# A change to a kernel

A Trainium2 kernel in raw Bass. Each change is traced through the code before it is run; then its result is given, and at the end why.

## The inputs

From the reference program:

~~~python
D_MODEL = 1024
BATCH = 1
SEQ = 1024
DEPTH = 1
N_MIXERS = 2
MLSTM_HEADS = 4
MLSTM_DK = 128
MLSTM_DV = D_MODEL // MLSTM_HEADS
MLSTM_CHUNK = 128
QK_WIDTH = MLSTM_HEADS * MLSTM_DK
V_WIDTH = MLSTM_HEADS * MLSTM_DV
N_GATE_COLS = 4 * MLSTM_HEADS
MLSTM_IN_WIDTH = 2 * QK_WIDTH + 2 * V_WIDTH + N_GATE_COLS
FORGET_BIAS = 3.0
POOL_WINDOWS = (2, 4, 8, 16)
POOL_GROUPS = len(POOL_WINDOWS)
POOL_GROUP_WIDTH = D_MODEL // POOL_GROUPS
D_FF = 4 * D_MODEL
PLE_DIM = 256
N_MLSTM_LAYERS = (DEPTH + N_MIXERS - 1) // N_MIXERS
N_POOL_LAYERS = DEPTH // N_MIXERS
EPS = 1e-6
RWKV_HEADS = 8
RWKV_HEAD_DIM = 64
RWKV_WIDTH = RWKV_HEADS * RWKV_HEAD_DIM
DECAY_LORA = 64
ICLR_LORA = 64
GN_EPS = 64e-5
ATT_HEADS = 8
ATT_HEAD_DIM = 64
ATT_WIDTH = ATT_HEADS * ATT_HEAD_DIM
KV_LATENT = 128
IDX_HEADS = 8
IDX_HEAD_DIM = 64
TOPK_MAX = 256
Q_BLOCK = 128
NUM_BUCKETS = 32
MAX_DISTANCE = 128
NORM_EPS = 1e-6
N_SHIFT = 3 * RWKV_WIDTH + DECAY_LORA + ICLR_LORA
N_IN = sum(COL_SIZES)
def setup_inputs(seed=0):
    out = dict(first_inputs(seed))
    for name, value in second_inputs(seed + 1).items():
        if name != "x":
            out[name + "_2"] = value
    return out
def setup_inputs(seed=0):
    import zlib
    import numpy as np
    out = dict(_drawn_inputs(seed))
    spreads = {}
    factors = {'norm_ple': 8.0,
     'ple_gate_b': 8.0,
     'ada_b_2': 5.023,
     'norm_g_2': 4.541,
     'w2_2': 5.173,
     'a0_2': 2.76,
     'k_k_2': 74.681,
     'k_a_2': 3.061,
     'lnx_g_2': 58.431,
     'lnx_b_2': 200.0,
     'kv_norm_g_2': 8.0,
     'w_uk_2': 4.048,
     'rel_bias_2': 23.42}
    for name, (base, spread) in spreads.items():
        noise = np.random.default_rng([zlib.crc32(name.encode()), seed]).standard_normal(out[name].shape)
        drawn = base * np.exp(spread * noise) if base else spread * noise
        out[name] = __import__('jax').numpy.asarray(drawn.astype(out[name].dtype))
    for name, factor in factors.items():
        out[name] = (out[name] * factor).astype(out[name].dtype)
    return out
~~~

## The kernel

This version passes the check below. Parts that the changes do not touch are left out, as marked.

~~~python
import numpy as np
import concourse.bass as bass
from concourse import mybir
from concourse.alu_op_type import AluOpType as ALU
F32 = mybir.dt.float32
F32R = mybir.dt.float32r
ACT = mybir.ActivationFunctionType
AX = mybir.AxisListType.X
P = 128
T = 1024
D = 1024
HALF = 512
KT = D // P
EPS = 1e-6
MH = 4
DV = D // MH
L = 128
# ... lines 18 to 22 left out
RP = 4
RL = 64
LEVELS = 6
# ... lines 26 to 33 left out
LOWEST = -3.0e38
PARAMS = [("norm_mix", 8), ("norm_mlp", 8), ("norm_ple", 8), ("norm_final", 8), ("head_norm", 8),
          ("ple_gate_b", 8), ("c", 8), ("ada_b", 24), ("norm_g", 8), ("mu", 13), ("w0", 4), ("a0", 4),
          ("k_k", 4), ("k_a", 4), ("r_k", 4), ("lnx_g", 4), ("lnx_b", 4), ("kv_norm", 1),
          ("final_g", 8), ("b_gates", 1)]
PCOL = {}
for _n, _w in PARAMS:
    PCOL[_n] = sum(w for _, w in PARAMS[:len(PCOL)])
NPARAM = sum(w for _, w in PARAMS)
CONSTS = [("ident", 128), ("ones", 128), ("head_ones", 128), ("causal", 128), ("mask_fwd", 128),
          ("mask_bwd", 128), ("mask_ra", 128), ("levels", LEVELS * RL), ("level0t", RL),
          ("eye2", RL)]
CCOL = {}
for _n, _w in CONSTS:
    CCOL[_n] = sum(w for _, w in CONSTS[:len(CCOL)])
NCONST = sum(w for _, w in CONSTS)
NDIST = 384
QK, HSUM, VT, KTOK, SPARE = 0, 8, 16, 24, 28
NH, NL = 8, 16
# ... lines 53 to 58 stand in the diff
    j = np.arange(P)[None, :]
    def put(name, a):
        c[:, CCOL[name]:CCOL[name] + a.shape[1]] = a
    put("ident", (i == j).astype(np.float32))
    put("ones", np.ones((P, P), np.float32))
    put("head_ones", (i // RL == j // RL).astype(np.float32))
    put("causal", np.where(j <= i, 0.0, FAR).astype(np.float32))
    put("mask_fwd", np.where(j >= i, 0.0, BIG).astype(np.float32))
    put("mask_bwd", np.where(j <= i, 0.0, BIG).astype(np.float32))
    il, t = i % RL, np.arange(RL)[None, :]
    put("mask_ra", np.concatenate([t >= il, t > il], axis=1).astype(np.float32))
# ... lines 70 to 76 stand in the diff
    return c
def distance_buckets():
    hot = np.zeros((32, NDIST), np.float32)
    for i in range(256):
        d = 255 - i
        if d < 16:
            b = d
        else:
            b = min(31, 16 + int(np.floor(np.log(d / 16.0) / np.log(8.0) * 16 + 1e-9)))
        hot[b, i] = 1.0
    return hot
class Steps:
    def __init__(self, eng, sem):
        self.eng, self.sem, self.n = eng, sem, 0
    def done(self, ins):
        self.n += 1
        ins.then_inc(self.sem, 1)
        self.eng.wait_ge(self.sem, self.n)
def wait_apart(eng, sem, value, passed):
# ... lines 96 to 99 left out
IN_USE = []
def new_semaphore(nc):
    def allocate(name):
        IN_USE.append(nc.alloc_semaphore(name))
# ... lines 104 to 110 left out
class Stream:
    def __init__(self, nc, m, name):
        S = new_semaphore(nc)
# ... lines 114 to 120 left out
    def loads(self, sp, weights, units, others=None):
# ... lines 122 to 135 left out
    def hi(self, act, n, s):
        act.wait_ge(self.loaded[s], (n - s) * 8 + 16)
        act.wait_ge(self.products, n * 2)
        self.nc.scalar.copy(self.m.w_hi[:, s, :], self.m.w_raw[:, s, :]).then_inc(self.hi_ready, 1)
    def his(self, act, units):
        act.wait_ge(self.loaded[0], 16)
        self.nc.scalar.copy(self.m.w_hi[:, 0, :], self.m.w_raw[:, 0, :]).then_inc(self.hi_ready, 1)
# ... lines 143 to 218 left out
class Units:
    def __init__(self, nc, m, name, halves):
        S = new_semaphore(nc)
# ... lines 222 to 230 left out
    def hi(self, act, n):
        act.wait_ge(self.loaded[n % SLOTS], 16 * (n // SLOTS + 1))
        self.nc.scalar.copy(self.m.hi4[:, n % SLOTS, :], self.m.raw4[:, n % SLOTS, :]).then_inc(self.hi_ready, 1)
# ... lines 234 to 243 left out
    def half_product(self, pe, n, bank, hf, hi, lo, taken, before, ready=None):
# ... lines 245 to 261 left out
def scan_mask(nc, m, u):
    d = SCAN_UNITS[u][0]
    mask = m.const("mask_bwd" if d else "mask_fwd").unsqueeze(1).to_broadcast([P, MH, L])
    nc.gpsimd.tensor_tensor(m.tmp[:, 4 + d, :].rearrange("p (h t) -> p h t", h=MH), m.tmp[:, d, :].rearrange("p (h t) -> p h t", h=MH),
                            mask, ALU.add).then_inc(m.masked, 1)
# ... lines 267 to 274 left out
def mlstm_front(nc, m):
    S = new_semaphore(nc)
    earlier = len(IN_USE)
# ... lines 278 to 317 left out
    with nc.Block() as block:
# ... lines 319 to 375 left out
        def _(pe):
            def turn_values(n):
                pe.wait_ge(taken, 2 * n + 2)
                for hf in range(2):
                    if n > V1:
                        pe.wait_ge(v_copied, 2 * (n - V1) + hf - 1)
                    for c in range(4):
                        last = nc.tensor.transpose(m.ps[:, 6 + hf, c * P:(c + 1) * P],
                                                   m.chunk(VSLOT + n % 4, slice(hf * HALF + c * P, hf * HALF + (c + 1) * P)), m.const("ident"))
                    last.then_inc(v_turned, 1)
            def turn_keys(c):
# ... lines 387 to 390 left out
                for h in range(MH):
                    last = nc.tensor.transpose(m.ps[:, 6 + c % 2, h * P:(h + 1) * P],
                                               m.chunk(QK + MH + h, slice(c * L, (c + 1) * L)), m.const("ident"))
                last.then_inc(k_turned, 1)
            def squares_summed(k):
                if k == 1:
                    pe.wait_ge(consts_loaded, 16)
                if 1 <= k < 3:
                    pe.wait_ge(all_added, k)
                    nc.tensor.matmul(m.ps[:, 5 + k, :], m.const("ones"), even[:, half(k - 1)], start=True, stop=True
# ... lines 401 to 409 left out
            for n in range(2, FRONT):
# ... lines 411 to 421 left out
                if n == 11:
                    pe.wait_ge(v_copied, 16)
                    pe.wait_ge(exp_ready, 4)
                    for q, r in enumerate((g, w, em)):
                        nc.tensor.transpose(m.ps[:, 6, 64 * q:64 * q + 64], r, m.const("ident")[0:64, 0:64]
                                            ).then_inc(turned, 1)
        @block.scalar
        def _(act):
# ... lines 430 to 450 left out
            for n in range(2, FRONT):
# ... lines 452 to 455 left out
                if n == 5:
                    act.wait_ge(loaded, 64)
                    step.done(nc.scalar.activation(e1, frow, ACT.Abs))
                    step.done(nc.scalar.activation(e1, e1, ACT.Exp, scale=-1.0))
# ... lines 460 to 467 left out
                if V1 <= v < K1:
                    for hf in range(2):
                        act.wait_ge(v_turned, 2 * (v - V1) + hf + 1)
                        h, part = divmod(v - V1, 2)
                        nc.scalar.copy(m.values[:, 4 * hf:4 * hf + 4, h, part * P:(part + 1) * P],
# ... lines 473 to 477 left out
                if n >= Q1:
                    c = 2 * (n - Q1) + 1
                    act.wait_ge(k_turned, c + 1)
                    nc.scalar.copy(m.ktok(c), m.ps[:, 6 + c % 2, :]).then_inc(k_copied[1], 1)
# ... lines 482 to 507 left out
        def _(dve):
# ... lines 509 to 540 left out
            for n in range(1, FRONT):
# ... lines 542 to 551 left out
                if n == 3:
# ... lines 553 to 555 left out
                    step.done(nc.vector.scalar_tensor_tensor(lf, frow, 0.0, e1, ALU.min, ALU.subtract))
                    for rs, ts, _ in dirs:
                        step.done(nc.vector.tensor_tensor_scan(b[rs, ts], lf[rs, ts], zero[rs], 0.0, ALU.add, ALU.add))
                    step.done(nc.vector.tensor_tensor(g, irow, b, ALU.subtract))
                    for rs, ts, _ in dirs:
                        step.done(nc.vector.tensor_tensor_scan(cm[rs, ts], g[rs, ts], g[rs, ts], LOWEST, ALU.max, ALU.max))
# ... lines 562 to 573 left out
                if n == 7:
                    dve.wait_ge(mprev_moved, 48)
                    nc.vector.tensor_scalar(mx, cm, mprev, None, ALU.max).then_inc(max_ready, 1)
                    step.done(nc.vector.tensor_tensor(mlast, mprev, ends[:, 0:1], ALU.max))
# ... lines 578 to 591 left out
def mlstm_scan(nc, m):
# ... lines 593 to 604 left out
    S = new_semaphore(nc)
    earlier = len(IN_USE)
# ... lines 607 to 627 left out
    with nc.Block() as block:
# ... lines 629 to 726 left out
        def _(dve):
# ... lines 728 to 754 left out
            def update_states(u, hs):
                d, c, s = units[u]
                r = scan_row(d, c)
                for h in hs:
# ... lines 759 to 762 left out
                    else:
                        ins = nc.vector.scalar_tensor_tensor(st, st, m.decay_b[:, r + h:r + h + 1], upd, ALU.mult, ALU.add)
# ... lines 765 to 800 left out
def block_one_tail(nc, m):
    S = new_semaphore(nc)
# ... lines 803 to 857 left out
    with nc.Block() as block:
        @block.sync
        def _(sp):
# ... lines 861 to 869 left out
            def after_attention_unit(i):
# ... lines 871 to 882 left out
                elif i == 10:
                    sp.wait_ge(bias_stored, 16)
                    sp.dma_start(m.d["bias_copies"], m.d["bias_rows"].unsqueeze(1).to_broadcast([AH, P, NDIST])
                                 ).then_inc(bias_stored, 16)
                elif i == 12:
                    sp.wait_ge(bias_stored, 32)
                    for h in range(AH):
                        src = m.d["bias_copies"][h]
                        sp.dma_start(m.flat(BW, 2)[:, h * 256:(h + 1) * 256],
# ... lines 892 to 919 left out
        def _(pe):
# ... lines 921 to 926 left out
            def token_sums(bank, tile):
                return nc.tensor.matmul(m.ps[:, bank, :], m.const("ones"), tile, start=True, stop=True)
            def turn_heads(f):
                for hf in range(2):
# ... lines 931 to 934 left out
                    for c in range(4):
                        last = nc.tensor.transpose(m.ps[:, 4 + q % 4, c * P:(c + 1) * P],
                                                   m.chunk(HS + 4 * hf + c, slice(f * P, (f + 1) * P)), m.const("ident"))
# ... lines 938 to 945 left out
            def ada_columns(part):
                def issue(k):
# ... lines 948 to 950 left out
                    if c < 3 * KT:
                        ins = nc.tensor.matmul(m.ps[:, 6, c:c + 1], acc[:, c * P:(c + 1) * P], m.const("ones")[:, 0:1],
# ... lines 953 to 956 left out
            def block_sum(tile, t, col):
                return nc.tensor.matmul(m.ps[:, 6, col:col + 1], tile[:, t * P:(t + 1) * P], m.const("ones")[:, 0:1],
                                        start=True, stop=True)
            def block_spread(bank, stat, t, col):
                return nc.tensor.matmul(m.ps[:, bank, t * P:(t + 1) * P], stat[:, col:col + 1].to_broadcast([P, P]),
                                        m.const("ident"), start=True, stop=True)
# ... lines 963 to 1054 left out
            def turn(bank, chunk, hf, done):
                for t in range(4):
                    last = nc.tensor.transpose(m.ps[:, bank, t * P:(t + 1) * P],
                                               m.chunk(chunk, slice(hf * HALF + t * P, hf * HALF + (t + 1) * P)), m.const("ident"))
                last.then_inc(done, 1)
# ... lines 1060 to 1070 left out
            def after_unit(i):
                hf, u = divmod(i, NA)
                if u == 2:
                    pe.wait_ge(ckv_squared, hf + 1)
                    nc.tensor.matmul(m.ps[:, 4, :], m.const("ones"), ckv_r[hf], start=True, stop=True).then_inc(ckv_summed, 1)
# ... lines 1076 to 1097 left out
        def _(act):
            def square_and_round(j, before, squared, added, done, gain):
# ... lines 1100 to 1102 left out
                nc.scalar.mul(m.rounded(NH_T + k, half(hf)), x, m.par(gain, k)).then_inc(done, 1)
# ... lines 1104 to 1106 left out
            def root(tile, ready, count, done):
                act.wait_ge(ready, count)
                nc.scalar.activation(tile, tile, ACT.Sqrt).then_inc(done, 1)
# ... lines 1110 to 1121 left out
            def rounded_heads(f):
                for hf in range(2):
                    act.wait_ge(h_gated, 2 * f + hf + 1)
                    nc.scalar.copy(m.rounded(GH_T + f, half(hf)), m.chunk(GL_T + f, half(hf))).then_inc(g_hi, 1)
# ... lines 1126 to 1185 left out
            def join_copies(hf):
                for q, tile in enumerate((S2[hf], S1[hf])):
                    act.wait_ge(j_spread, 2 * hf + q + 1)
                    nc.scalar.copy(tile, m.ps[:, 7 - q, :]).then_inc(j_copied, 1)
# ... lines 1190 to 1193 left out
            nc.scalar.copy(m.rounded(PWH, n=2), m.chunk(PW, n=2)).then_inc(p_hi, 1)
            nc.scalar.copy(m.rounded(PHI, n=2), m.chunk(PR, n=2)).then_inc(p_hi, 1)
# ... lines 1196 to 1210 left out
            for i in range(2 * NA):
# ... lines 1212 to 1227 left out
                if i == 8:
                    act.wait_ge(bias_ready, 1)
                    nc.scalar.copy(brow, m.ps[0:AH, 5, 0:NDIST]).then_inc(bias_copied, 1)
# ... lines 1231 to 1309 left out
        def _(dve):
            def rest_of_input(j, before, done, lo_done, gain):
                k, hf = divmod(j - before, 2)
                dve.wait_ge(done, 2 * k + hf + 1)
# ... lines 1314 to 1338 left out
            for n in range(W0):
# ... lines 1340 to 1351 left out
                if n in (2, 3):
                    for c in range(4 * n - 8, 4 * n - 4):
                        hc = m.chunk(HS + c).rearrange("p (h v) -> p h v", h=MH)
                        nc.vector.tensor_tensor(hc, hc, ss[:, c * MH:(c + 1) * MH].unsqueeze(2).to_broadcast([P, MH, DV]),
# ... lines 1356 to 1386 left out
            for g in range(FF_GROUPS):
# ... lines 1388 to 1398 left out
                for q in range(KT):
# ... lines 1400 to 1407 left out
                    if g == 2 and q == 3:
                        step = Steps(dve, mod_steps)
                        dve.wait_ge(ada_turned, 1)
                        step.done(nc.vector.tensor_tensor(m.mod[:], m.ps[:, 6, 0:3 * KT], m.pars("ada_b"), ALU.add))
                        step.done(nc.vector.scalar_tensor_tensor(g_join[:], m.mod[:, 8:16], 1.0, m.pars("norm_g"),
                                                                 ALU.add, ALU.mult))
                        step.done(nc.vector.tensor_tensor(g_join[:], g_join[:], m.pars("norm_final"), ALU.mult))
# ... lines 1415 to 1540 left out
def score_rows(m, b):
# ... lines 1542 to 1544 left out
    at = sum(P * (c + 1) for c in range(2, b))
    return m.flat(SCORES, 4)[:, at:at + n]
# ... lines 1547 to 1560 left out
def select_and_project(nc, m):
    S = new_semaphore(nc)
# ... lines 1563 to 1589 left out
    LONG = 14 * RL
    keep = m.flat(SCORES, 4)[:, 25 * P:25 * P + LONG]
# ... lines 1592 to 1600 left out
    with nc.Block() as block:
# ... lines 1602 to 1643 left out
        def _(pool):
# ... lines 1645 to 1651 left out
            for j in range(HALVES):
# ... lines 1653 to 1682 left out
                if p is not None:
                    pool.wait_ge(e2_ready, p + 1)
                    nc.gpsimd.tensor_tensor(R, R, X, ALU.mult).then_inc(r_ready, 1)
                    nc.gpsimd.tensor_copy(m.pl[:, p, :], X[:, RL - 1:T:RL]).then_inc(ends_ready, 1)
# ... lines 1687 to 1691 left out
        def _(pe):
# ... lines 1693 to 1701 left out
            def head_sums(done):
                for hf in range(2):
                    nc.tensor.matmul(m.ps[:, 4 + hf, :], m.const("head_ones"), X[:, half(hf)], start=True, stop=True
                                     ).then_inc(done, 1)
# ... lines 1706 to 1836 left out
        def _(dve):
# ... lines 1838 to 1854 left out
            for i, (b, h) in enumerate(index_units):
# ... lines 1856 to 1860 left out
                else:
                    dve.wait_ge(relu_used, i)
                    ins = nc.vector.scalar_tensor_tensor(acc, relus[i % NR][:, 0:n], wi, acc, ALU.mult, ALU.add)
                ins.then_inc(relu_used, 1)
                if h == AH - 1:
                    dve.wait_ge(relu_used, i + 1)
                    nc.vector.tensor_tensor(acc[:, n - P:n], acc[:, n - P:n], m.const("causal"), ALU.add).then_inc(masked, 1)
# ... lines 1868 to 1873 left out
            nc.vector.memset(keep[:, 0:LONG:RL], 0.0).then_inc(keep_ready, 1)
            nc.vector.tensor_scalar(rest_mu, m.pars("mu"), -1.0, 1.0, ALU.mult, ALU.add).then_inc(consts_ready, 1)
            nc.vector.tensor_scalar(rest_ka, m.pars("k_a"), -1.0, 1.0, ALU.mult, ALU.add).then_inc(consts_ready, 1)
            done = 0
            for b in range(2, T // P):
                x = score_rows(m, b)
                dve.wait_ge(masked, b - 1)
                for r in range(ROUNDS):
# ... lines 1882 to 1887 left out
                    if done:
                        dve.wait_ge(topk_step, done)
                    nc.vector.max(top8, x).then_inc(topk_step, 1)
                    dve.wait_ge(topk_step, done + 1)
                    nc.vector.match_replace(x, top8, x, TAKEN).then_inc(topk_step, 1)
                    done += 2
            dve.wait_ge(topk_step, done)
# ... lines 1895 to 1897 left out
def sparse_attention(nc, m):
    S = new_semaphore(nc)
# ... lines 1900 to 1907 left out
    bwin = m.flat(BW, 2).rearrange("p (h j) -> p h j", h=AH)
# ... lines 1909 to 1926 left out
    with nc.Block() as block:
# ... lines 1928 to 1941 left out
        def _(pe):
# ... lines 1943 to 1955 left out
            def turn(u):
# ... lines 1957 to 1960 left out
                for kb in range(b + 1):
                    last = nc.tensor.transpose(m.ps[:, 4 + kb // 4, (kb % 4) * P:(kb % 4 + 1) * P],
                                               s[u % 4][:, kb * P:(kb + 1) * P], m.const("ident"))
                last.then_inc(turned, 1)
            def outputs(k):
# ... lines 1966 to 1985 left out
                for q in range(2):
                    last = nc.tensor.matmul(m.ps[64 * q:64 * q + 64, pair_bank(k), P:2 * P],
                                            recip[k % 2][:, q:q + 1].to_broadcast([P, 64]), m.const("ident"), start=True, stop=True)
# ... lines 1989 to 2001 left out
        def _(act):
# ... lines 2003 to 2008 left out
            def copy_spread(k):
                act.wait_ge(o_ready, k + 1)
                if values_with(k):
                    block_of, half_of = values_with(k)
                    nc.scalar.copy(value_tile(block_of)[:, 256 * half_of:256 * half_of + 256], m.ps[:, pair_bank(k), 256:512]
# ... lines 2014 to 2016 left out
                nc.scalar.copy(spread[k % 2], m.ps[:, pair_bank(k), P:2 * P]).then_inc(spread_copied, 1)
            exp(0)
            act.wait_ge(v_made, 1)
            nc.scalar.copy(value_tile(0), m.ps[:, 6, :]).then_inc(v_taken[0], 1)
            exp(1)
            for u, (b, h) in enumerate(units):
# ... lines 2023 to 2025 left out
                nc.scalar.copy(pt[u % 4][:, 0:P * (b + 1)], m.psflat[:, 4 * HALF:4 * HALF + P * (b + 1)]).then_inc(copied, 1)
# ... lines 2027 to 2032 left out
        def _(pool):
            for b in range(NB):
# ... lines 2035 to 2041 left out
                nc.gpsimd.tensor_tensor(bsel[b % 2][:, :, 256 - w:], bwin[:, :, 256 - w:],
                                        sel[:, n - w:n].unsqueeze(1).to_broadcast([P, AH, w]), ALU.add).then_inc(biased, 1)
        @block.vector
        def _(dve):
            nc.vector.memset(sel0[:, 0:P], 0.0)
            nc.vector.tensor_scalar(sel0[:, P:2 * P], m.const("causal"), -1.0, DROP, ALU.is_lt, ALU.mult).then_inc(sel_ready, 1)
# ... lines 2048 to 2072 left out
                b, h = units[2 * k]
                dve.wait_ge(o_ready, k + 1)
                dve.wait_ge(spread_copied, k + 1)
                nc.vector.tensor_tensor(m.chunk(YB + h // 2, slice(b * P, (b + 1) * P)), m.ps[:, pair_bank(k), 0:P], spread[k % 2],
                                        ALU.mult).then_inc(y_done, 1)
            logits(0)
            logits(1)
            dve.wait_ge(v_made, 2)
            nc.vector.tensor_copy(value_tile(1), m.ps[:, 7, :]).then_inc(v_taken[1], 1)
            for u in range(N):
                if u + AHEAD < N:
                    logits(u + AHEAD)
                if u % 2:
                    invert_sums(u // 2)
                    if u >= 3:
                        scale(u // 2 - 1)
            scale(PAIRS - 1)
    for sem in m.retired:
        nc.release_semaphore(sem)
def make_finish_stream(nc, m):
# ... lines 2093 to 2098 stand in the diff
    y1, y1_masked, y1_cleared = S("inverse_y1"), S("inverse_y1_masked"), S("inverse_y1_cleared")
    q0, q1, rows_grown, cols_grown = S("inverse_q0"), S("inverse_q1"), S("inverse_rows_grown"), S("inverse_cols_grown")
    g_ready, g_copied, wt_ready, wt_copied = S("g_ready"), S("g_copied"), S("wt_ready"), S("wt_copied")
    uv_ready, uv_copied = S("uv_ready"), S("uv_copied")
    u_ready, u_added, rs_ready, rs_copied = S("u_ready"), S("u_added"), S("rs_ready"), S("rs_copied")
    y_ready, y_added = S("y_ready"), S("y_added")
    s_ready, s_added, s_scaled = S("s_ready"), S("s_added"), S("s_scaled")
    w, t = m.wflat, m.tflat
    mats_s = w[:, 2048:6144].rearrange("p (d c h a x) -> p d c h a x", d=2, c=2, h=2, a=RP)
    wt = w[:, 6144:7168].rearrange("p (d q a x) -> p d q a x", d=2, q=2, a=RP)
    uv = w[:, 7168:8192].rearrange("p (d x) -> p d x", d=2)
    inv, invt = t[:, 0:512], t[:, 512:1024]
# ... lines 2111 to 2116 stand in the diff
    def tile64(q):
        return slice(64 * q, 64 * q + 64)
    def heads(ap):
        return ap.rearrange("p (b a c) -> p b a c", a=RP, b=2)
    def hx(ap, p, hh):
        return heads(ap)[:, hh, p, :]
    def cell(p):
        return slice(p * RL, p * RL + RL)
    def keys(c, p, hh):
        return m.chunk((RB, RK)[c % 2] + p, slice(c // 2 * P + 64 * hh, c // 2 * P + 64 * hh + 64))
    def values(c, p, hh, rows=slice(None)):
        return m.chunk((RV, RA)[c % 2] + p, slice(c // 2 * P + 64 * hh, c // 2 * P + 64 * hh + 64), rows=rows)
    def all_values(c, rows):
        return m.chunk((RV, RA)[c % 2], slice(c // 2 * P, c // 2 * P + P), rows=rows, n=RP).rearrange(
            "r a (b x) -> r b a x", b=2)
    def banks(i):
        return 2 * (i % 2), 2 - 2 * (i % 2)
    def blocks(ap, l, q):
        return ap.rearrange("r (n two s) -> r n two s", two=2, s=1 << l)[:, :, q, :]
    def compact(ap, l):
        return ap.rearrange("r (n s) -> r n s", s=1 << l)
    def half_cell(p):
        return slice(32 * p, 32 * p + 32)
    def y1_bank(i, l, hh):
        return rows_bank(i, hh) if l % 2 else 3 - rows_bank(i, hh)
    def q0_bank(i, l, hh):
        return 3 - y1_bank(i, l, hh)
    def q1_bank(i, l, hh):
        return y1_bank(i, l, hh) if l < LAST else 3 - rows_bank(i, hh)
    def rows_count(i, l, hh):
        return 2 * ((LAST - 1) * i + l - 1) + hh + 1
    def cols_count(i, l, hh):
        return 2 * (LAST * i + l - 1) + hh + 1
    def rows_bank(i, hh):
        return abs(3 * (i % 2) - hh)
    def chunk_cols(c):
        return slice(RL * c, RL * c + RL)
    groups = [(p, par) for p in range(RP) for par in range(2)]
    z_loaded = [S(f"attn_z_loaded{k}") for k in range(4)]
    gb_loaded, attn_gated, attn_hi, attn_lo = S("gb_loaded"), S("attn_gated"), S("attn_hi"), S("attn_lo")
    with nc.Block() as block:
        @block.sync
        def _(sp):
# ... lines 2160 to 2166 stand in the diff
            for k in range(4, KT):
                sp.wait_ge(mats_masked, 4 * k + 2)
# ... lines 2169 to 2174 stand in the diff
            def chunk_products(i):
                for par in range(2):
                    if i:
                        pe.wait_ge([wt_copied, uv_copied][par], 2 * i)
                    cols = chunk_cols(2 * i + par)
                    for p in range(RP):
                        for q, g in enumerate((RB, RK)):
                            for hh in range(2):
                                last = nc.tensor.matmul(m.ps[tile64(par ^ q), banks(i)[par] + hh, p * P:(p + 1) * P],
                                                        m.chunk(g + p, cols, rows=tile64(hh)),
                                                        m.ra[tile64(hh), :, p, cols], start=True, stop=True)
                    last.then_inc(mats, 2)
            def turn(i):
                A, B = banks(i)
                for par in range(2):
                    pe.wait_ge(mats_masked, 4 * i + par + 1)
                    for p in range(RP):
                        for q, g in enumerate((RB, RK)):
                            last = nc.tensor.matmul(m.ps[tile64(par ^ q), A + par, p * P:(p + 1) * P],
                                                    m.chunk(g + p, chunk_cols(2 * i + par)), m.const("ident"),
                                                    start=True, stop=True)
                    last.then_inc(turned, 1)
                pe.wait_ge(mats_masked, 4 * i + 4)
                for g, at in ((RA, 0), (RV, 256)):
                    for p, par in groups:
                        for hh in range(2):
                            o = tile64(par ^ hh if g == RA else 1 - par)
                            last = nc.tensor.matmul(m.ps[o, B + hh, at + p * RL:at + (p + 1) * RL],
                                                    m.chunk(g + p, chunk_cols(2 * i + par), rows=tile64(hh)),
                                                    eye[tile64(hh)], start=True, stop=True)
                    last.then_inc(turned, 1)
            def level0(i):
                pe.wait_ge(first_cols, 4 * i + 4)
                pe.wait_ge(tok_copied, 5 * i + 2)
                for p, par in groups:
                    for hh in range(2):
                        o = tile64(par ^ hh)
                        last = nc.tensor.matmul(m.ps[tile64(par), rows_bank(i, hh), cell(p)], hx(x0, p, hh)[o], eye[o],
                                                start=True, stop=True)
# ... lines 2214 to 2221 stand in the diff
                return nc.tensor.matmul(m.ps[tile64(par), q0_bank(i, l, hh), half_cell(p)], hx(invt, p, hh)[o],
                                        blocks(hx(y1s[l], p, hh)[o], l, 0), start=True, stop=True)
            def q1_product(i, l, hh, p, par):
                o = tile64(par ^ hh)
                return nc.tensor.matmul(m.ps[o, q1_bank(i, l, hh), half_cell(p)], hx(y1s[l], p, hh)[o],
                                        blocks(hx(invt, p, hh)[o], l, 1), start=True, stop=True)
            def level(i, l):
                if l == 1:
# ... lines 2230 to 2235 stand in the diff
                if l == 1:
                    pe.wait_ge(first_rows, 2 * i + 2)
                else:
                    pe.wait_ge(rows_grown, rows_count(i, l - 1, 1))
                for p, par in groups:
                    last = y1_product(i, l, 1, p, par)
                    if l > 1:
                        before = q1_product(i, l - 1, 1, p, par)
                last.then_inc(y1, 1)
                if l > 1:
                    before.then_inc(q1, 1)
                n = 2 * (LAST * i + l - 1)
                pe.wait_ge(y1_masked, n + 1)
                if l == 1:
                    pe.wait_ge(invt_ready, i + 1)
                    pe.wait_ge(tok_copied, 5 * (i + 1))
                else:
                    pe.wait_ge(cols_grown, cols_count(i, l - 1, 0))
                if l == LAST:
                    for hh in range(2):
                        if hh:
                            pe.wait_ge(y1_masked, n + 2)
# ... lines 2258 to 2265 left out
                pe.wait_ge(y1_masked, n + 2)
# ... lines 2267 to 2273 left out
            def apply_inverse(i):
                B = banks(i)[1]
                for p, par in groups:
                    for hh in range(2):
                        k = tile64(1 - par)
                        last = nc.tensor.matmul(m.ps[tile64(par ^ hh), rows_bank(i, hh), cell(p)],
                                                mats_s[k, i % 2, par, hh, p, 64:128], values(2 * i + par, p, hh, k),
# ... lines 2281 to 2283 left out
                for p in range(RP):
                    for hh in range(2):
                        for par in range(2):
                            o = tile64(par ^ hh)
                            last = nc.tensor.matmul(m.ps[tile64(hh), B + par, p * 64:(p + 1) * 64],
                                                    hx(ra_tok, p, hh)[o], hx(invt, p, hh)[o], start=True, stop=True)
                last.then_inc(wt_ready, 2)
                pe.wait_ge(g_copied, 2 * i + 2)
                for p, par in groups:
                    for hh in range(2):
                        o = tile64(par ^ hh)
                        last = nc.tensor.matmul(m.ps[tile64(par), rows_bank(i, hh), cell(p)], hx(invt, p, hh)[o], hx(g_s, p, hh)[o],
                                                start=True, stop=True)
                last.then_inc(uv_ready, 2)
            def read_state(c):
                r = tile64(c % 2)
# ... lines 2300 to 2305 left out
                for p in range(RP):
                    for hh in range(2):
                        last = nc.tensor.matmul(m.ps[r, 4 + hh, p * 64:(p + 1) * 64], wt[tile64(hh), c // 2 % 2, c % 2, p, :],
                                                st[tile64(hh), p, :], start=True, stop=True)
# ... lines 2310 to 2312 left out
                for p in range(RP):
                    for hh in range(2):
                        last = nc.tensor.matmul(m.ps[tile64(hh), 6, p * 64:(p + 1) * 64], st[tile64(hh), p, :],
                                                m.chunk(RR + p, chunk_cols(c), rows=tile64(hh)), start=True, stop=True)
                last.then_inc(rs_ready, 1)
            def use_u(c):
                pe.wait_ge(u_added, c + 1)
                for p in range(RP):
                    for hh in range(2):
                        last = nc.tensor.matmul(m.ps[tile64(hh), 7, p * 64:(p + 1) * 64], keys(c, p, hh), values(c, p, hh),
# ... lines 2323 to 2325 left out
                for p in range(RP):
                    for hh in range(2):
                        last = nc.tensor.matmul(m.ps[tile64(hh), 6, 256 + p * 64:256 + (p + 1) * 64], values(c, p, hh),
                                                mats_s[:, c // 2 % 2, c % 2, hh, p, 0:64], start=True, stop=True)
                last.then_inc(y_ready, 1)
            for i in range(NPAIR):
# ... lines 2332 to 2344 left out
                for l in range(3, LEVELS):
                    level(i, l)
                apply_inverse(i)
            for c in (2 * NPAIR - 2, 2 * NPAIR - 1):
                read_state(c)
                use_u(c)
        @block.gpsimd
        def _(pool):
            nc.gpsimd.memset(st, 0.0).then_inc(zero_state, 1)
            nc.gpsimd.memset(m.xtra[:], 0.0).then_inc(y1_cleared, 1)
            for l in (4, 5):
                nc.gpsimd.memset(y1s[l], 0.0).then_inc(y1_cleared, 1)
            lv = m.const("level0t").unsqueeze(1).to_broadcast([P, RP, RL])
            for i in range(NPAIR):
                if i:
                    pool.wait_ge(invt_ready, i)
                    pool.wait_ge(attn_gated, min(i, 4))
                    pool.wait_ge(attn_lo, max(i - 4, 0))
                for n, (par, hh) in enumerate(((0, 0), (0, 1), (1, 0), (1, 1))):
                    r = tile64(par)
                    if n:
                        pool.wait_ge(first_cols, 4 * i + n)
                    pool.wait_ge(mats_masked, 4 * i + n + 1)
                    nc.gpsimd.tensor_tensor(heads(x0)[tile64(par ^ hh), hh], mats_s[r, i % 2, par, hh, :, 64:128], lv[r],
                                            ALU.mult).then_inc(first_cols, 1)
# ... lines 2370 to 2375 stand in the diff
                    nc.gpsimd.tensor_tensor(m.chunk(YB + k), m.chunk(YB + k), m.chunk(Z_AT + k), ALU.mult).then_inc(attn_gated, 1)
                else:
                    pool.wait_ge(attn_hi, k + 1)
                    nc.gpsimd.tensor_tensor(m.rounded(YB + k), m.chunk(YB + k), m.rounded(YB_HI + k).bitcast(F32), ALU.subtract
                                            ).then_inc(attn_lo, 1)
        @block.scalar
        def _(act):
            def by_pair(ap):
                return ap.rearrange("p (a x) -> p a x", a=RP)
            def by_head(ap):
                return ap.rearrange("p b (a x) -> p b a x", a=RP)
            def state_output(c):
                act.wait_ge(rs_ready, c + 1)
                nc.scalar.copy(m.chunk(RC, chunk_cols(c), n=RP), by_pair(m.ps[:, 6, 0:256])).then_inc(rs_copied, 1)
            for i in range(NPAIR):
                if i:
                    state_output(2 * i - 2)
                A, B = banks(i)
                act.wait_ge(turned, 4 * i + 2)
                for par in range(2):
                    nc.scalar.copy(m.chunk((RB, RK)[par], slice(i * P, (i + 1) * P), n=RP), by_pair(m.ps[:, A + par, :])
                                   ).then_inc(tok_copied, 1)
                act.wait_ge(turned, 4 * i + 4)
                nc.scalar.copy(ra_tok.rearrange("p (b x) -> p b x", b=2), m.ps[:, B:B + 2, 0:256]).then_inc(tok_copied, 1)
                for par in range(2):
                    k = tile64(1 - par)
# ... lines 2402 to 2407 stand in the diff
                for par in range(2):
                    act.wait_ge(wt_ready, 2 * i + par + 1)
                    nc.scalar.copy(wt[:, i % 2, par, :, :], by_pair(m.ps[:, B + par, 0:256])).then_inc(wt_copied, 1)
                if i < 4:
                    act.wait_ge(attn_gated, i + 1)
                    nc.scalar.copy(m.rounded(YB_HI + i), m.chunk(YB + i)).then_inc(attn_hi, 1)
                for h in range(2):
                    act.wait_ge(uv_ready, 2 * i + h + 1)
                    nc.scalar.copy(uv[:, i % 2, 256 * h:256 * h + 256], m.ps[:, rows_bank(i, h), 0:256]).then_inc(uv_copied, 1)
            for c in (2 * NPAIR - 2, 2 * NPAIR - 1):
                state_output(c)
        @block.vector
        def _(dve):
            def by_pair(ap):
                return ap.rearrange("p (a x) -> p a x", a=RP)
            def by_head(ap):
                return ap.rearrange("p (a b) -> p a b", b=RL)
            def mask_products(i):
                ra = m.const("mask_ra").unsqueeze(1).to_broadcast([P, RP, P])
                for n, (par, hh) in enumerate(((0, 0), (0, 1), (1, 0), (1, 1))):
                    dve.wait_ge(mats, 4 * i + n + 1)
                    nc.vector.tensor_tensor(mats_s[:, i % 2, par, hh], by_pair(m.ps[:, banks(i)[par] + hh, :]), ra, ALU.mult
                                            ).then_inc(mats_masked, 1)
            def first_inverse(i):
                for h in range(2):
                    dve.wait_ge(y1, 2 * LEVELS * i + h + 1)
                    nc.vector.tensor_tensor(by_head(inv[:, 256 * h:256 * h + 256]), by_head(m.ps[:, rows_bank(i, h), 0:256]),
                                            eye.unsqueeze(1).to_broadcast([P, RP, RL]), ALU.add).then_inc(first_rows, 1)
            def mask_level(i, l, h):
                lv = blocks(m.const("levels")[:, l * RL:(l + 1) * RL], l, 0).unsqueeze(1).to_broadcast([P, RP, RL >> (l + 1), 1 << l])
                dve.wait_ge(y1, 2 * (LEVELS * i + l) + h + 1)
                nc.vector.tensor_tensor(blocks(y1s[l][:, 256 * h:256 * h + 256], l, 0).rearrange("r (a n) s -> r a n s", a=RP),
                                        compact(m.ps[:, y1_bank(i, l, h), 0:128], l).rearrange("r (a n) s -> r a n s", a=RP),
                                        lv, ALU.mult).then_inc(y1_masked, 1)
            def grow_rows(i, l, h):
                x = blocks(inv[:, 256 * h:256 * h + 256], l, 0)
                dve.wait_ge(q0, rows_count(i, l, h))
                nc.vector.tensor_tensor(x, x, compact(m.ps[:, q0_bank(i, l, h), 0:128], l), ALU.add).then_inc(rows_grown, 1)
            def grow_cols(i, l, h):
                x = blocks(invt[:, 256 * h:256 * h + 256], l, 1)
# ... lines 2448 to 2455 stand in the diff
                    for h in range(2):
                        grow_rows(i, l, h)
                    grow_cols(i, l, 0)
                else:
                    for h in range(2):
                        grow_cols(i, l, h)
            def add_u(c):
                i, r = c // 2, tile64(c % 2)
                dve.wait_ge(uv_copied, 2 * i + 2)
                dve.wait_ge(u_ready, c + 1)
                nc.vector.tensor_tensor(all_values(c, r), m.ps[r, 4:6, 0:256].rearrange("r b (a x) -> r b a x", a=RP),
                                        heads(uv[:, i % 2, :])[r], ALU.add).then_inc(u_added, 1)
            def add_state_and_output(c):
                dve.wait_ge(s_ready, c + 1)
                nc.vector.tensor_tensor(st, st, by_pair(m.ps[:, 7, 0:256]), ALU.add).then_inc(s_added, 1)
                dve.wait_ge(s_added, c + 1)
                nc.vector.tensor_tensor(st, st, m.pl[:, :, c:c + 1].to_broadcast([P, RP, RL]), ALU.mult
                                        ).then_inc(s_scaled, 1)
                dve.wait_ge(y_ready, c + 1)
# ... lines 2475 to 2478 left out
            for i in range(NPAIR):
# ... lines 2480 to 2485 left out
                if i == 0:
                    dve.wait_ge(y1_cleared, 3)
# ... lines 2488 to 2493 left out
                for l in range(3, LEVELS):
                    level(i, l)
            for c in (2 * NPAIR - 2, 2 * NPAIR - 1):
# ... lines 2497 to 2499 left out
GB_AT = [24, 25, 26, 27, 32, 33, 34, 35]
# ... lines 2501 to 2505 left out
def load_projected(sp, m, n, chunk, loaded):
    sp.dma_start(m.chunk(chunk).rearrange("p (h t) -> p h t", h=2), m.d["hn_out"][n].rearrange("h p t -> p h t")
                 ).then_inc(loaded, 16)
# ... lines 2509 to 2512 left out
def finish_outputs(nc, m, out):
    S = new_semaphore(nc)
# ... lines 2515 to 2552 left out
    with nc.Block() as block:
        @block.sync
        def _(sp):
# ... lines 2556 to 2560 left out
            for k in range(4):
                load_projected(sp, m, 13 + k, F_Z + k, z_loaded)
            sp.wait_ge(summed, N)
            for k in range(KT):
                load_projected(sp, m, 21 + k, F_GA + k, ga_loaded[k])
# ... lines 2566 to 2578 left out
        def _(pe):
            for n, (p, hf) in enumerate(unit):
                nc.tensor.matmul(m.ps[:, n, :], m.const("head_ones"), rwkv(p, hf), start=True, stop=True).then_inc(meaned, 1)
            for n in range(N):
                pe.wait_ge(squared, n + 1)
                nc.tensor.matmul(m.ps[:, n, :], m.const("head_ones"), gsq[n], start=True, stop=True).then_inc(summed, 1)
# ... lines 2585 to 2596 left out
            def last_sums(hf):
                pe.wait_ge(o_added, (KT - 1) * (hf + 1))
                for t in range(4):
                    last = nc.tensor.matmul(m.ps[:, 4 + hf, t:t + 1], S1[hf][:, t * P:(t + 1) * P], m.const("ones")[:, 0:1],
                                            start=True, stop=True)
                last.then_inc(o_summed, 1)
            def last_spread(hf):
                pe.wait_ge(o_inverse, hf + 1)
                for t in range(4):
                    last = nc.tensor.matmul(m.ps[:, 6 + hf, t * P:(t + 1) * P], stat[hf][:, t:t + 1].to_broadcast([P, P]),
                                            m.const("ident"), start=True, stop=True)
                last.then_inc(o_spread, 1)
            for i in range(2 * KT):
# ... lines 2610 to 2613 left out
                for k in range(KT):
# ... lines 2615 to 2617 left out
                    hi, lo = MERGED_HI[k], GB_AT[k]
# ... lines 2619 to 2630 left out
        def _(act):
# ... lines 2632 to 2635 left out
            def rounded_rwkv(n):
                p, hf = unit[n]
                act.wait_ge(gn_gated, n + 1)
                nc.scalar.copy(m.rounded(F_HI + p, half(hf)), rwkv(p, hf)).then_inc(y_hi, 1)
            def rounded_merged(c):
                for hf in range(2):
                    act.wait_ge(merged, 2 * c + hf + 1)
                    nc.scalar.copy(m.rounded(MERGED_HI[c], half(hf)), m.chunk(GB_AT[c], half(hf))).then_inc(m_hi, 1)
# ... lines 2644 to 2687 left out
        def _(pool):
# ... lines 2689 to 2699 left out
            def add_merged(c):
                for hf in range(2):
                    pool.wait_ge(taken, JA + 2 * c + hf + 1)
                    g = m.chunk(GB_AT[c], half(hf))
# ... lines 2704 to 2735 left out
        def _(dve):
            def take_attention(j):
                c, hf = divmod(j, 2)
                g = m.chunk(GB_AT[c], half(hf))
# ... lines 2740 to 2746 left out
            def rest_of_merged(c):
                for hf in range(2):
                    dve.wait_ge(m_hi, 2 * c + hf + 1)
                    g = m.chunk(GB_AT[c], half(hf))
                    nc.vector.tensor_tensor(m.rounded(GB_AT[c], half(hf)), g, m.rounded(MERGED_HI[c], half(hf)).bitcast(F32),
                                            ALU.subtract).then_inc(m_lo, 1)
            for n, (p, hf) in enumerate(unit):
                dve.wait_ge(meaned, n + 1)
                nc.vector.scalar_tensor_tensor(rwkv(p, hf), m.ps[:, n, :], -1.0 / RL, rwkv(p, hf), ALU.mult, ALU.add
                                               ).then_inc(centred, 1)
            for n in range(N):
                dve.wait_ge(summed, n + 1)
                nc.vector.tensor_scalar(rt[n], m.ps[:, n, :], 1.0 / RL, GN_EPS, ALU.mult, ALU.add).then_inc(var, 1)
# ... lines 2760 to 2825 left out
def build(nc, stop=None):
# ... lines 2827 to 2838 left out
    at = nc.sbuf_base
# ... lines 2840 to 2857 left out
    m.params = sb("par", [P, NPARAM])
# ... lines 2859 to 2864 left out
    m.ps = nc.alloc_psum_tensor("ps", [P, 8, HALF], F32)
# ... lines 2866 to 2871 left out
    m.flat = lambda c, n: m.chunk(c, n=n).rearrange("p a b -> p (a b)")
    m.values = nc.alloc_sbuf_tensor_at("values_by_head", [P, NC, MH, DV + 1], F32, offset=at + 4 * (2 * SLOTS + VT) * 1024)
    m.ktok = lambda c: m.flat(KTOK, 8)[:, 32 + c * 512:32 + (c + 1) * 512]
    m.spare = m.flat(KTOK, 8)[:, 32 + 8 * 512:8 * 1024]
    m.const = lambda name: m.consts[:, CCOL[name]:CCOL[name] + dict(CONSTS)[name]]
    m.par = lambda name, k: m.params[:, PCOL[name] + k:PCOL[name] + k + 1]
# ... lines 2878 to 2917 left out
    par = np.zeros((P, NPARAM), np.float32)
# ... lines 2919 to 2956 left out
~~~

## The check

Each version is built for the chip and then run in the instruction-level simulator with its race detector on. The run must end, and the outputs must be finite and agree with the reference within bounds. A version can fail by a data race, a semaphore race, a deadlock, NaN or inf, wrong values, a read of memory that it has not written, or a refusal by the build. The simulator fills memory that was never written with NaN and refuses most reads of bytes that still belong to an earlier tile. The race detector takes semaphore waits and drains, with what follows from them, as order. Queue order serves between TensorE's matmuls and transposes, except in the row-tile case below; on another engine it does not order a compute instruction's write after an earlier compute instruction's read, whatever the distance. It also counts as data races, when nothing orders them, two engines on one PSUM bank and 32-partition quadrant, reads included; two matmuls from different row tiles of one tiling mode into one bank and quadrant; and two Pool instructions in which different Q7 cores both read or both write the same 16 partitions, the cores being counted from each operand's start partition. A wait on an engine's compute instruction covers its earlier compute instructions. Most reads of SBUF or PSUM bytes last written under another tensor's name are refused, padding included.

## Change 1, to the kernel above

~~~diff
--- before.py
+++ after.py
@@ -53,6 +53,7 @@
 QA, QI, CKV, KW, LT, LK, KD, WUK, BW, QABS, YB = 24, 28, 32, 33, 34, 35, 36, 37, 38, 0, 28
 SCORES, SCORE_LAST, HN_UNITS = 24, 32, 37
 RR, RA, RK, RV, RC, RB = 0, 4, 8, 12, 16, 20
+MASKED_FROM = 2
 def constant_tile():
     c = np.zeros((P, NCONST), np.float32)
     i = np.arange(P)[:, None]
@@ -70,7 +71,8 @@
     lev = []
     for n in range(LEVELS):
         b = 1 << n
-        lev.append(((il // b) % 2 == 1) & (t // b == il // b - 1))
+        row, col = (il, t) if n < MASKED_FROM else (t, il)
+        lev.append(((row // b) % 2 == 1) & (col // b == row // b - 1))
     put("eye2", (il == t).astype(np.float32))
     put("level0t", ((t % 2 == 1) & (il == t - 1)).astype(np.float32))
     put("levels", np.concatenate(lev, axis=1).astype(np.float32))
@@ -2093,6 +2095,7 @@
     m.finish = Units(nc, m, "finish", FINISH_HALVES)
 def rwkv_scan(nc, m):
     S = new_semaphore(nc)
+    level_keys = S("level_keys")
     mats, mats_masked = S("chunk_products"), S("chunk_products_masked")
     turned, tok_copied = S("tok_turned"), S("tok_copied")
     first_rows, first_cols, invt_ready, zero_state = S("inverse_rows0"), S("inverse_cols0"), S("inverse_turned0"), S("zero_state")
@@ -2111,6 +2114,7 @@
     g_s, ra_tok, x0 = t[:, 1536:2048], t[:, 2048:2560], t[:, 2816:3328]
     y1s = [None, m.xtra[:, 0:512], m.xtra[:, 512:1024], m.xtra[:, 1024:1536], t[:, 1024:1536], t[:, 3328:3840]]
     st = t[:, 2560:2816].rearrange("p (a v) -> p a v", a=RP)
+    by_level = m.flat(GB_AT[0], 2).rearrange("p (l h a x) -> p l h a x", l=LEVELS - MASKED_FROM, h=2, a=RP)
     NPAIR = NC
     LAST = LEVELS - 1
     eye = m.const("eye2")
@@ -2160,7 +2164,7 @@
             for k in range(4):
                 sp.wait_ge(mats_masked, 2 * k + 1)
                 load_projected(sp, m, 13 + 4 + k, Z_AT + k, z_loaded[k])
-            for k in range(4):
+            for k in range(2, 4):
                 sp.wait_ge(mats_masked, 4 * k + 2)
                 load_projected(sp, m, 21 + KT + k, GB_AT[k], gb_loaded)
             sp.wait_ge(attn_gated, 4)
@@ -2169,6 +2173,9 @@
                 load_projected(sp, m, 21 + KT + k, GB_AT[k], gb_loaded)
                 if k > 5:
                     m.finish.load(sp, k - 6, finish_weights(m, k - 6))
+            sp.wait_ge(y1, 2 * LEVELS * NPAIR)
+            for k in range(2):
+                load_projected(sp, m, 21 + KT + k, GB_AT[k], gb_loaded)
             sp.wait_ge(gb_loaded, 16 * KT)
         @block.tensor
         def _(pe):
@@ -2214,8 +2221,9 @@
                 last.then_inc(y1, 2)
             def y1_product(i, l, hh, p, par):
                 r = tile64(par)
+                keys_b = by_level[r, l - MASKED_FROM, hh, p, :] if l >= MASKED_FROM else mats_s[r, i % 2, par, hh, p, 64:128]
                 return nc.tensor.matmul(m.ps[tile64(par ^ hh), y1_bank(i, l, hh), half_cell(p)],
-                                        mats_s[r, i % 2, par, hh, p, 64:128], blocks(hx(inv, p, hh)[r], l, 0),
+                                        keys_b, blocks(hx(inv, p, hh)[r], l, 0),
                                         start=True, stop=True)
             def q0_product(i, l, hh, p, par):
                 o = tile64(par ^ hh)
@@ -2230,6 +2238,7 @@
                     pe.wait_ge(first_rows, 2 * i + 1)
                 else:
                     pe.wait_ge(rows_grown, rows_count(i, l - 1, 0))
+                    pe.wait_ge(level_keys, 2 * ((LEVELS - MASKED_FROM) * i + l - MASKED_FROM + 1))
                 for p, par in groups:
                     last = y1_product(i, l, 0, p, par)
                 last.then_inc(y1, 1)
@@ -2370,6 +2379,14 @@
                 pool.wait_ge(first_cols, 4 * i + 4)
                 nc.gpsimd.tensor_tensor(invt.rearrange("p (a b) -> p a b", b=RL), x0.rearrange("p (a b) -> p a b", b=RL),
                                         eye.unsqueeze(1).to_broadcast([P, 2 * RP, RL]), ALU.add).then_inc(invt_ready, 1)
+                for l in range(MASKED_FROM, LEVELS):
+                    if i:
+                        pool.wait_ge(y1, 2 * (LEVELS * (i - 1) + l + 1))
+                    for par in range(2):
+                        r = tile64(par)
+                        mask = m.const("levels")[r, l * RL:(l + 1) * RL].unsqueeze(1).unsqueeze(1).to_broadcast([64, 2, RP, RL])
+                        nc.gpsimd.tensor_tensor(by_level[r, l - MASKED_FROM], mats_s[r, i % 2, par, :, :, 64:128], mask,
+                                                ALU.mult).then_inc(level_keys, 1)
                 k = i % 4
                 if i < 4:
                     pool.wait_ge(z_loaded[i], 16)
@@ -2402,6 +2419,13 @@
                     nc.scalar.copy(all_values(2 * i + par, k), by_head(m.ps[k, B:B + 2, 256:512])).then_inc(tok_copied, 1)
                 if i:
                     state_output(2 * i - 1)
+                else:
+                    act.wait_ge(y1_cleared, 3)
+                for l in range(MASKED_FROM, LEVELS):
+                    for h in range(2):
+                        act.wait_ge(y1, 2 * (LEVELS * i + l) + h + 1)
+                        nc.scalar.copy(blocks(y1s[l][:, 256 * h:256 * h + 256], l, 0), compact(m.ps[:, y1_bank(i, l, h), 0:128], l)
+                                       ).then_inc(y1_masked, 1)
                 for h in range(2):
                     act.wait_ge(g_ready, 2 * i + h + 1)
                     nc.scalar.copy(g_s[:, 256 * h:256 * h + 256], m.ps[:, rows_bank(i, h), 0:256]).then_inc(g_copied, 1)
@@ -2448,8 +2472,9 @@
                 dve.wait_ge(q1, cols_count(i, l, h))
                 nc.vector.tensor_tensor(x, x, compact(m.ps[:, q1_bank(i, l, h), 0:128], l), ALU.add).then_inc(cols_grown, 1)
             def level(i, l):
-                mask_level(i, l, 0)
-                mask_level(i, l, 1)
+                if l < MASKED_FROM:
+                    mask_level(i, l, 0)
+                    mask_level(i, l, 1)
                 if l > 1:
                     grow_cols(i, l - 1, 1)
                 if l < LAST:
~~~

### Trace

1. The hunks, in order.
- `MASKED_FROM = 2`.
- `levels` constant: levels 2 to 5 are stored transposed.
- New semaphore `level_keys`.
- `by_level`: chunks 24 and 25 (`GB_AT[0]`, two chunks, 2048 floats) viewed as l=4, h=2, a=4, x=64.
- SP: the early gb loop loads only k=2,3.
- SP: loads k=0,1 (chunks 24, 25) move to the end, behind `y1 >= 2*LEVELS*NPAIR`.
- `y1_product`: the stationary operand is `by_level` for l>=2.
- PE `level`: new wait on `level_keys` for l>=2.
- Pool: per pair 8 `tensor_tensor` ops, `mats_s` times mask into `by_level`.
- ACT: per pair 8 copies from PSUM `y1_bank` into `y1s[l]`, incrementing `y1_masked`.
- DVE: `mask_level` only for l=1.

2. Mathematics. Is masking the stationary operand equal to masking the product? The product is out[row, t] = sum over k of A[k, row] * inv[k, t], for t in even blocks of size b = 2^l. The old mask kept row in an odd block and t//b == row//b - 1. The new constant at partition k, column row, is `(t//b)%2==1 & (il//b == t//b-1)`, which keeps A[k,row] only for k in the block just before row's odd block. At level l, `inv` is block diagonal with blocks of size b: level0 plus `eye` gives size 2, and `grow_rows` at level l-1 adds masked terms inside 2^l blocks. So inv[k,t] is nonzero only for k and t in one block, and both forms agree. Level 1 keeps the old orientation, since `n < MASKED_FROM`.

3. Shapes and operands. Pool: out `by_level[r, l-2]` is [64,2,4,64], the input `mats_s[r, i%2, par, :, :, 64:128]` is [64,2,4,64], and the mask is broadcast to [64,2,4,64]. All are SBUF and all start at partition 64*par, so each Q7 core reads and writes its own partitions. ACT: `blocks(..., l, 0)` of 256 columns gives [128, 128/s, s]; `compact` of 128 columns gives [128, 128/s, s]. These match, and ScalarE may read PSUM. The matmul operands both sit on rows `r`. The operands are legal.

4. `level_keys` counts. Pool adds 8 per pair. PE waits for `2*(4i + l - 2 + 1)`: i=0, l=2 gives 2; i=0, l=5 gives 8; i=7, l=5 gives 64 = 8*8. Both par writes precede the reads. Pool's overwrite waits for `y1 >= 2*(6(i-1)+l+1)`. `y1` rises 12 per pair, and after level l of pair i-1 it stands at 12(i-1)+2l+2, the same number. The write after read is closed there. Pool's read of `mats_s` follows its own `mats_masked` wait of 4i+4. DVE rewrites that half at i+2, after `mats`, which PE raises after passing `level_keys` for pair i.

5. First write of chunks 24 and 25. The first SP loop loads `Z_AT + k` and is unchanged; the value of `Z_AT` is left out. The old gb loads into 24 and 25 had `mats_masked` waits of 2 and 6 of their own, behind the `Z_AT` loop's wait for 7; the Pool writes follow 4. The late DMA waits for `y1 >= 96` with NPAIR = 8 (T/L), the last PE read of `by_level`, and SP still waits for `gb_loaded` 128 from 2+4+2 loads. Closed by that wait.

6. `y1_masked` now has two incrementers. Per pair: DVE 2 (l=1), ACT 8, total 10 = 2*LAST, as before. PE waits `n+1`, n = 2(5i+l-1). At i=0, l=1 the wait for 1 can only be met by DVE, because ACT's first copy needs `y1 >= 5`, which PE raises in level 2, after the waits for 1 and 2. At l=2 DVE has no further increment until `y1` of the next pair, which PE raises after the wait for 10. Each value has one source. Overwriting `y1s[l]` follows ACT's wait on `y1` of pair i, a later matmul than the q0/q1 readers of pair i-1.

7. PSUM banks, ACT against DVE. For i=0: `rows_bank` = hh. `y1_bank`: l=1 gives 0,1; l=2 gives 3,2; l=3 gives 0,1. `q1_bank(0,1,1)` = 1, `q1_bank(0,2,1)` = 2. In DVE `level(0,2)` the first op is now `grow_cols(0,1,1)`, reading bank 1, while ACT reads 3 and 2. No shared bank. `grow_rows(0,2,h)` reads banks 0,1; `grow_cols(0,2,0)` reads bank 3 after q1, which follows the `y1_masked` wait that covers ACT's read of bank 3.

8. PE writes after ACT's reads. `q1_product(0,2,1)` writes bank 2 during level 3, after `pe.wait_ge(y1_masked, n + 2)` of level 2 = 4, ACT's read of bank 2. Closed.

9. PE writes after DVE's reads: does an order vanish with the masks? Previously DVE ran `mask_level(l,0)`, `mask_level(l,1)`, `grow_cols(l-1,1)`, `grow_rows(l,0)`. PE level 3 first writes `y1_bank(0,3,0)` = 0 after `rows_grown` for (2,0), the read of bank 0. It then writes bank 1 and q1 bank 2 after `rows_grown` for (2,1). `grow_cols(0,1,1)` on bank 1 precedes both on DVE and is covered.

10. The q0 write of level 2, hh=1: `q0_bank(0,2,1)` = 3-2 = 1, the bank that `grow_cols(0,1,1)` reads. It also reads `hx(invt,p,1)`, which that op writes. The mask increments never covered this op, since it came after them on DVE, so the wait must be a `cols_grown` wait; lines 2267 to 2273 that hold it are left out and untouched. For hh=0 the printed `cols_grown, cols_count(i,l-1,0)` covers bank 0's neighbour read: `grow_cols(0,1,0)` reads `q1_bank(0,1,0)` = 0 = `q0_bank(0,2,0)`. Closed.

11. Level 3 write of `y1_bank(0,3,..)` and level 4 write of bank 3: `grow_cols(0,2,0)` read bank 3; q0 of level 3 (bank 3) waits on `cols_grown` for (2,0). At l=5, `q1_bank` = 3,2 = `y1_bank(4)`, covered by ACT's later increments. `apply_inverse` writes banks 0,1 after the waits for `n+1`, `n+2` = 9, 10 on ACT's level-5 reads.

12. Deadlock. ACT now blocks in the level copies after `state_output(2i-1)` and before `g_ready`. The copies need PE levels 2 to 5. `state_output(2i-1)` needs `rs_ready` = 2i from `read_state(2i-1)`. The printed PE loop runs levels 3 to 5 after the omitted lines 2332 to 2344, which hold `level(i,1)`, `level(i,2)`, `read_state` and `use_u`. If `read_state(2i-1)` stands after the `y1_masked` wait of `level(i,2)`, PE waits for ACT while ACT waits for `rs_ready`: a cycle at i=1. That order is not printed. The split `range(3, LEVELS)` shows levels 1 and 2 interleaved with state work. On Pool, the new waits on `y1` of pair i-1 need nothing later from Pool; `attn_hi` for i>=4 came in pairs 0 to 3.

13. Pool neighbours. The `invt` op and the new ops touch matching partitions from start 0 or 64, so no core crosses. The following `attn_gated` op touches chunks 28 to 31 and `Z_AT`, after its DMA wait.

14. Weighing. Values, counts, shapes and printed bank orders hold. The riskiest new access is ACT's copy out of `y1_bank`, closed by its `y1` wait and PE's `y1_masked` waits. The open point is step 12, which rests on omitted lines; no printed line shows the cycle. The forecast is a pass, with deadlock as the main alternative.

Verdict before the run: it passes the check (chance of passing: 52 in 100).

### Result

The version failed with a data race.

~~~text
RaceCondition: Serialization hazard (Pool instruction with Q7 core 4 reading SBUF partitions 64-79 then Pool instruction with Q7 core 0 reading SBUF partitions 64-79): the earlier instruction is Pool instruction #413 and engine Pool is only synchronized with Pool instructions through #412 when the current instruction issues; two Q7 cores both reading, or both writing, the same 16 SBUF partitions at the same time can corrupt data and hang the Pool engine (seen on trn2 hardware). Make the Pool engine wait for the earlier instruction's completion before it issues the current one.
Earlier instruction:
I-21414 :  PL TensorTensor wait:S[inverse_cols0]>=4 out=[dt.float32@tmp_set+512:[[4096, 128], [1, 512]]] in=[dt.float32@tmp_set+2816:[[4096, 128], [1, 512]], dt.float32@con_set+1344:[[1408, 128], [0, 8], [1, 64]]] op=AluOpType.add  update:S[inverse_turned0]++1
Current instruction:
I-21416 :  PL TensorTensor out=[dt.float32@region3_set+524288:[[8192, 64], [1, 512]]] in=[dt.float32@wbuf_set+527424:[[8192, 64], [128, 8], [1, 64]], dt.float32@con_set+91136:[[1408, 64], [0, 2], [0, 4], [1, 64]]] op=AluOpType.mult  update:S[level_keys]++1
~~~

## Trying a fix

The message's earlier instruction is the 128-partition `invt` add: core 4 reads 64-79. The current one is the `par = 1` product of level 2, whose operands start at partition 64, so core 0 reads 64-79. The change's `by_level` products put no wait after the `invt` add, so Pool is synchronized only through #412; step 13 wrongly treats starts 0 and 64 as the same core map. The `par = 0` products agree with the full-width map. The same slip stands at the other end: the next `tensor_tensor` on `YB + k` spans 128 partitions behind the level 5, `par = 1` product, and `z_loaded` orders no Pool work. A repair needs `invt_ready >= i + 1` before the products and all eight `level_keys` increments of the pair after them. Within the loop, equal partitions keep equal cores.

~~~diff
--- before.py
+++ after.py
@@ -2380,4 +2380,5 @@
                 nc.gpsimd.tensor_tensor(invt.rearrange("p (a b) -> p a b", b=RL), x0.rearrange("p (a b) -> p a b", b=RL),
                                         eye.unsqueeze(1).to_broadcast([P, 2 * RP, RL]), ALU.add).then_inc(invt_ready, 1)
+                pool.wait_ge(invt_ready, i + 1)
                 for l in range(MASKED_FROM, LEVELS):
                     if i:
@@ -2388,4 +2389,5 @@
                         nc.gpsimd.tensor_tensor(by_level[r, l - MASKED_FROM], mats_s[r, i % 2, par, :, :, 64:128], mask,
                                                 ALU.mult).then_inc(level_keys, 1)
+                pool.wait_ge(level_keys, 2 * (LEVELS - MASKED_FROM) * (i + 1))
                 k = i % 4
                 if i < 4:
~~~

Both switches of core map now wait for completed Pool work. `invt_ready` reaches `i + 1` with the preceding add, and `level_keys` reaches 8 * (i + 1) with the pair's last product, so neither wait can block on later Pool work. The next pair's first operation already waits for the gating operation. What remains is the ScalarE order of step 12: a deadlock with `state_output` could have been hidden, because the run stopped in pair 0. Chance of passing: 66 in 100.

The patched version passed the check.

The run confirms that the two added waits leave no race that the check finds, and that step 12's deadlock does not occur; the patched version was not run on a chip. The patch cures the fault, and gives up the overlap of the `invt` add with the level 2, `par = 0` product. The `level_keys` wait was not tested alone. "put no wait after the `invt` add" is false for later pairs: under `if i:` a `y1` wait stands there, but for pair i-1.

## Why change 1 failed

The rule that decides the case is the check's: two Pool instructions in which different Q7 cores both read, or both write, the same 16 partitions are a race unless a completion wait or an explicit drain separates them, and cores are counted from each operand's start partition. The Trainium skill, GPSIMD Engine Reference, likewise states that consecutive Pool instructions are no barrier between cores. Before the change, `first_cols` waits stood between the `x0` products and before the `invt` add, and the one Pool operation between that add and the next pair's `invt_ready` wait, the gating multiply or the subtract, spanned 128 partitions too.

The message reports corruption and hangs on trn2. Nothing was run on a chip.

The trace in hindsight. Step 13 went wrong: "The `invt` op and the new ops touch matching partitions from start 0 or 64, so no core crosses." Step 3's "each Q7 core reads and writes its own partitions" does not compare the new ops with their neighbours. The printed loop above showed the guard: every 64-partition `x0` op after the first waits `first_cols, 4 * i + n`, and `invt` waits `first_cols, 4 * i + 4`. The new loop had none at i=0, and its later `y1` wait, for pair i-1, does not cover the `invt` op of pair i. Step 13 also cleared the following `attn_gated` op on its DMA wait alone; by the same rule it races with the last `par` = 1 multiply, though no run showed that pair. The deadlock left open in step 12 did not occur in the patched version, which keeps those lines.

To carry over. When Pool compute instructions whose operands start at different partitions come near each other, number the Q7 cores from each operand's start partition. Where different cores both read, or both write, the same 16 partitions, look for a Pool wait on the earlier instruction's completion, on both sides of the added code and on the first trip, where an `if i:` wait is skipped.
